# A change to a kernel

A Trainium2 kernel in Tile for eight cores. Each change is traced through the code before it is run; then its result is given, and at the end why.

## The inputs

From the reference program:

~~~python
D_MODEL = 1024
BATCH = 1
SEQ = 1024
DEPTH = 1
CTX_LEN = 256
GRID_W = 64
CHUNK = 128
RET_HEADS = 4
RET_QK_DIM = 128
RET_V_DIM = 128
RET_WIDTH = RET_HEADS * RET_V_DIM
GMLP_GROUPS = 4
GMLP_GROUP_DIM = 128
GMLP_WIDTH = GMLP_GROUPS * GMLP_GROUP_DIM
MIX_WIDTH = RET_WIDTH + GMLP_WIDTH
IN_COLS = 4 * RET_WIDTH + 2 * GMLP_WIDTH
D_FF = 2816
N_MOD = 9
ROPE_BASE = 10000.0
EPS = 1e-6
kernel_name = "hybrid_retention_gmlp_macaron_dit"
_drawn_inputs = setup_float32
def setup_float32(seed: int = 0) -> dict:
    key = jax.random.key(0)
    ks = jax.random.split(key, 20)
    f32 = jnp.float32
    nrm = lambda k, s, sc: jax.random.normal(k, s, f32) * sc
    base_rate = np.log(-np.log(1.0 - 2.0 ** (-5.0 - np.arange(RET_HEADS)))).astype(np.float32)
    ret_decay = jnp.asarray(base_rate)[None, None, :] + nrm(ks[12], (DEPTH, 2, RET_HEADS), 0.05)
    return {
        "x": nrm(ks[0], (BATCH, SEQ, D_MODEL), 1.0),
        "c": nrm(ks[1], (BATCH, D_MODEL), 1.0),
        "ctx": nrm(ks[2], (BATCH, CTX_LEN, D_MODEL), 1.0),
        "c_ctx": nrm(ks[3], (D_MODEL,), 1.0),
        "w_ada": nrm(ks[4], (DEPTH, D_MODEL, N_MOD * D_MODEL), 0.02),
        "b_ada": nrm(ks[5], (DEPTH, N_MOD * D_MODEL), 0.02),
        "norm_g": 1.0 + nrm(ks[6], (DEPTH, 3, D_MODEL), 0.02),
        "ffn1_w1": nrm(ks[7], (DEPTH, D_MODEL, 2 * D_FF), D_MODEL ** -0.5),
        "ffn1_w2": nrm(ks[8], (DEPTH, D_FF, D_MODEL), D_FF ** -0.5),
        "w_in": nrm(ks[9], (DEPTH, D_MODEL, IN_COLS), D_MODEL ** -0.5),
        "ret_decay": ret_decay,
        "gmlp_ws": nrm(ks[10], (DEPTH, GMLP_GROUPS, CHUNK, CHUNK), 0.5 * CHUNK ** -0.5),
        "gmlp_bs": 1.0 + nrm(ks[11], (DEPTH, GMLP_GROUPS, CHUNK), 0.02),
        "w_out": nrm(ks[13], (DEPTH, MIX_WIDTH, D_MODEL), MIX_WIDTH ** -0.5),
        "ffn2_w1": nrm(ks[14], (DEPTH, D_MODEL, 2 * D_FF), D_MODEL ** -0.5),
        "ffn2_w2": nrm(ks[15], (DEPTH, D_FF, D_MODEL), D_FF ** -0.5),
        "final_g": 1.0 + nrm(ks[16], (D_MODEL,), 0.02),
    }
def setup_float32(seed=0):
    import zlib
    import numpy as np
    out = dict(_drawn_inputs(seed))
    spreads = {}
    factors = {}
    for name, (base, spread) in spreads.items():
        noise = np.random.default_rng([zlib.crc32(name.encode()), seed]).standard_normal(out[name].shape)
        drawn = base * np.exp(spread * noise) if base else spread * noise
        out[name] = __import__('jax').numpy.asarray(drawn.astype(out[name].dtype))
    for name, factor in factors.items():
        out[name] = (out[name] * factor).astype(out[name].dtype)
    return out
def setup_inputs():
    return {k: jnp.asarray(v).astype(jnp.bfloat16) for k, v in setup_float32(0).items()}
~~~

## The kernel

This version passes the check below. Parts that the changes do not touch are left out, as marked.

~~~python
import numpy as np
import concourse.tile as tile
from concourse import mybir, bass
from concourse.libnrt import (
    PhysicalAddress,
    TRN2_NUM_CORES_PER_NODE,
    get_dma_mask_from_physical,
    logical_to_physical_core_id,
)
NODE = TRN2_NUM_CORES_PER_NODE
BF = mybir.dt.bfloat16
F32 = mybir.dt.float32
AF = mybir.ActivationFunctionType
OP = mybir.AluOpType
ENG = mybir.EngineType
EPS = 1e-6
KS = 128.0 ** -0.5
GROUP_XOR = {1: 2, 2: 6, 3: 4}
CHUNKS = [2, 3, 3, 3]
PIECES = [((0, 512), (512, 1024)), ((0, 512), (512, 832), (832, 1024))]
MAGIC = float(0x5F3759DF)
I32 = mybir.dt.int32
def input_shard_spec():
    g = ("core_a", "core_b")
    return {
        "x": (None, g, None),
        "ctx": (None, g, None),
        "ffn1_w2": (None, "hbm", None),
        "ffn2_w2": (None, "hbm", None),
    }
# ... lines 31 to 74 left out
def kernel(tc, ins, outs):
    nc = tc.nc
    T = {k: nc.inline_tensor(v, name="tab_" + k) for k, v in _tables().items()}
# ... lines 78 to 90 left out
    ):
        V, A, PE, SP, PL = nc.vector, nc.scalar, nc.tensor, nc.sync, nc.gpsimd
        def mm_tile(dtype=F32, w=512):
            return mmp.tile([128, w], dtype, name="mm", tag="mm")
        def tp_tile(dtype=BF, w=512):
            return stp.tile([128, w], dtype, name="tp", tag="tp")
        def st_tile():
            return stp.tile([128, 512], F32, name="stt", tag="stt")
        mods = [act.tile([128, 8, 2 * nb], F32, name=f"mods{i}") for i, nb in enumerate((2, 3, 4))]
        r1 = [[act.tile([128, 2, w], BF, name=f"r1_{w}_{j}") for j in range(4)] for w in (192, 128)]
        r3 = [[act.tile([128, 4, 128], BF, name=f"r3_{t}_{j}") for j in (0, 1)] for t in (0, 1)]
        rC = [act.tile([128, 512], BF, name=f"rC_{i}") for i in range(3)]
        rS = [act.tile([128, 256], BF, name=f"rS_{i}") for i in range(3)]
        r4 = [[act.tile([128, b - a], BF, name=f"r4_{t}_{a}") for a, b in PIECES[t]] for t in (0, 1)]
        G = [nc.dram_tensor(f"G_{i}", [128, 4, w], BF) for i, w in enumerate((1024, 512, 512))]
        shared = [t[:] for t in mods]
        shared += [t[:] for t in r1[0] + r1[1] + r3[0] + r3[1] + rS + rC + r4[0] + r4[1]] + [t[:, :, :] for t in G]
        craw = cst.tile([16, 128], BF, name="craw")
        A.dma_start(out=craw[0:8, :], in_=ins["c"][0].rearrange("(k p) -> k p", p=128))
        A.dma_start(out=craw[8:16, :], in_=ins["c_ctx"].rearrange("(k p) -> k p", p=128))
        idb = cst.tile([128, 128], BF, name="idb")
# ... lines 112 to 116 left out
        brow = [cst.tile([1, n], BF, name=f"brow{i}") for i, n in enumerate(ada_n)]
        def load(dst, src, after=None):
            i = SP.dma_start(out=dst, in_=src)
            if after is not None:
                tc.add_manual_dep(i.ins, after.ins.name, sync_dep, reason="paced")
        def load_ada(i, after=None):
            n = ada_n[i]
            if wada[i] is None:
                wada[i] = wts.tile([128, 8, 512], BF, name="wada", tag="wada")[:, :, 0:n]
            load(wada[i], w_ada[:, :, bass.ds(sp_pid * n + ada_off[i], n)], after)
        def load_brow(i):
            n = ada_n[i]
            SP.dma_start(
                out=brow[i][:], in_=ins["b_ada"][0:1, bass.ds(sp_pid * n + ada_off[i], n)]
            )
        load_ada(0)
        load_brow(0)
        xt = [act.tile([128, 1024], BF, name=f"xt{t}", tag=f"xp{t}") for t in (0, 1)]
        ct = act.tile([64, 1024], BF, name="ct", tag="ctg8")
# ... lines 136 to 138 left out
        graw = cst.tile([24, 128], BF, name="graw")
        PL.dma_start(out=graw[:], in_=ins["norm_g"][0].rearrange("n (k p) -> (n k) p", p=128))
        ring = [0]
        def slot():
            w = wts.tile([128, 3072], BF, name="wslot", tag=f"slot{ring[0] % 12}")
            ring[0] += 1
            return w
        def load_w1(name, c, after=None):
# ... lines 147 to 161 left out
        def load_w2(name, i, after=None):
            w = slot()[:, 0 : 11 * 256].rearrange("p (k c) -> p k c", k=11)
            load(w, ins[name][0].rearrange("(k p) c -> p k c", p=128)[:, :, i * 256 : (i + 1) * 256], after)
            return w
        epst = cst.tile([128, 1], F32, name="epst")
        V.memset(epst[:], EPS)
        eps4 = cst.tile([128, 1], F32, name="eps4")
        V.memset(eps4[:], 4.0 * EPS)
        oD = cst.tile([128, 1], BF, name="oD")
        V.memset(oD[:], 1.0 / 1024.0)
        ones = cst.tile([128, 128], BF, name="ones")
        V.memset(ones[:], 1.0)
        pt5 = cst.tile([128, 128], BF, name="pt5")
        V.memset(pt5[:], 0.5)
        n_sem = 3 + 8 + 2 + 4 + 5 + 3
        with tc.collective(replica_groups=[list(range(8))], shared_outs=shared, sems=n_sem) as cc:
            sems = list(cc.sems)
            sA, sB1, sB2 = sems[0:3]
            s1, sS, sC, s3, s4, s5 = sems[3:11], sems[11], sems[12], sems[13:17], (sems[17:19], sems[19:22]), sems[22:25]
            def pair_send(dst, src, sem):
                for arm in tc.SwitchCoreId([ENG.Pool], n=NODE):
                    ph = arm.pa.phys
                    pd = PhysicalAddress.from_phys(ph ^ 1)
                    cc.remote_dma(
                        dst, src, remote_sem=sem, pid=pd.pnc, routing_id=pd.rid,
                        dma_engine_mask=get_dma_mask_from_physical(ph, ph ^ 1),
                    )
                cc.wait_inc(sem, 16, acquire=[dst])
            def warm(n, p=None):
                p = p or tp_tile(F32, 128)
                for _ in range(n):
                    PE.matmul(p[:, 0:128], ones[:], ones[:], start=True, stop=True)
            warm(34)
            csl = cst.tile([16, 128], BF, name="csl")
# ... lines 196 to 198 left out
            cT = cst.tile([128, 8, 2], BF, name="cT")
# ... lines 200 to 202 left out
                def __getitem__(self, key):
                    b = key[1]
                    lo = b.start if isinstance(b, slice) else b
                    i = max(n for n in range(3) if first[n] <= lo)
                    v = mods[i][:].rearrange("p r (j s) -> p (r j) s", s=2)
                    b = slice(lo - first[i], b.stop - first[i]) if isinstance(b, slice) else lo - first[i]
                    return v[:, b, key[2]]
            mT = Modulation()
            def ada_steps(i, sem, ps, sent):
                nb = ada_n[i] // 128
                for j in range(nb):
                    if j:
                        yield
                    o, c = slice(2 * j, 2 * j + 2), slice(j * 128, (j + 1) * 128)
                    PE.matmul(ps[:, o], brow[i][:, c], ones[0:1, 0:2], start=True, stop=False)
                    for k in range(8):
                        PE.matmul(ps[:, o], wada[i][:, k, c], cT[:, k, :], start=False, stop=(k == 7))
                mine = cst.tile([128, 8], F32, name="mine", tag="mine")[:, 0 : 2 * nb]
                ev = V.tensor_copy(out=mine, in_=ps[:, 0 : 2 * nb])
                inc = cc.remote_dma_broadcast_einops(mods[i][:], mine, remote_sem=sem, repeat="R p f -> S p R f")
                cc.wait_inc(sem, inc, acquire=[mods[i][:]])
                sent.append(ev)
            def ada_send(i, sem):
                sent = []
                for _ in ada_steps(i, sem, mm_tile(), sent):
                    pass
                return sent[0]
            ev_a = [None]
            def acol(name, n, m):
                a = cst.tile([128, 8, 2], F32, name=name)
                ev_a[0] = V.scalar_tensor_tensor(
                    out=a[:], in0=mT[:, m * 8 : m * 8 + 8, :], scalar=1.0,
                    in1=gT[:, n, :].unsqueeze(2).to_broadcast([128, 8, 2]), op0=OP.add, op1=OP.mult,
                )
                return a
            def rsqrt(src, n, scale=1.0, eps=epst):
                y = wrk.tile([128, 4], F32, name="qy", tag="qy")[:, 0:n]
                A.activation(out=y, in_=src, func=AF.Sqrt, bias=eps[:], scale=scale)
                V.reciprocal(out=y, in_=y)
                return y
            def newton2(src, n):
                x, y, z, t = [wrk.tile([128, 4], F32, name=f"nw{q}", tag=f"nw{q}", bufs=1)[:, 0:n] for q in range(4)]
                V.tensor_scalar(out=x, in0=src, scalar1=EPS, scalar2=None, op0=OP.add)
                PL.tensor_scalar(out=y.bitcast(I32), in0=x.bitcast(I32), scalar1=-0.5, scalar2=MAGIC, op0=OP.mult, op1=OP.add)
                PL.tensor_scalar(out=z, in0=x, scalar1=-0.5, scalar2=None, op0=OP.mult)
                for _ in range(3):
                    for j in range(n):
                        c = slice(j, j + 1)
                        PL.tensor_scalar(out=t[:, c], in0=y[:, c], scalar1=y[:, c], scalar2=z[:, c], op0=OP.mult, op1=OP.mult)
                    for j in range(n):
                        c = slice(j, j + 1)
                        PL.tensor_scalar(out=y[:, c], in0=t[:, c], scalar1=1.5, scalar2=y[:, c], op0=OP.add, op1=OP.mult)
                return y
            def newton_rsqrt(src, scale):
                x = wrk.tile([128, 1], F32, name="nx", tag="nx", bufs=1)
                PL.tensor_scalar(out=x[:], in0=src, scalar1=scale, scalar2=EPS, op0=OP.mult, op1=OP.add)
                y = wrk.tile([128, 1], F32, name="ny", tag="ny")
                PL.tensor_scalar(out=y[:].bitcast(I32), in0=x[:].bitcast(I32), scalar1=-0.5, scalar2=MAGIC, op0=OP.mult, op1=OP.add)
                z = wrk.tile([128, 1], F32, name="nz", tag="nz", bufs=1)
                PL.tensor_scalar(out=z[:], in0=x[:], scalar1=-0.5, scalar2=None, op0=OP.mult)
                t = wrk.tile([128, 1], F32, name="nt", tag="nt", bufs=1)
                for _ in range(3):
                    PL.tensor_scalar(out=t[:], in0=y[:], scalar1=y[:, 0:1], scalar2=z[:, 0:1], op0=OP.mult, op1=OP.mult)
                    PL.tensor_scalar(out=y[:], in0=t[:], scalar1=1.5, scalar2=y[:, 0:1], op0=OP.add, op1=OP.mult)
                return y
            def preload(func):
                z = wrk.tile([128, 1], F32, name="pre", tag="pre")
                A.activation(out=z[:], in_=epst[:], func=func)
            def diagonals(r, n):
                ds = []
                for j in range(n):
                    dgt = wrk.tile([128, 128], BF, name="dgt", tag="dgt")
                    V.tensor_scalar(out=dgt[:], in0=idb[:], scalar1=r[:, j : j + 1], scalar2=None, op0=OP.mult)
                    ds.append(dgt)
                return ds
            def spread(items, n, ps=None, eng=None, lo=0):
                ps = ps or mm_tile()
                for dgt, o, w in items:
                    k = w if dgt is not None else 1
                    PE.matmul(ps[:, o : o + w], ones[0:k, :], (ones if dgt is None else dgt)[0:k, 0:w], start=True, stop=True)
                rf = wrk.tile([128, 322], BF, name="rf", tag="rf", bufs=4)
                if eng is None:
                    A.copy(out=rf[:, lo:n], in_=ps[:, lo:n])
                else:
                    eng.tensor_copy(out=rf[:, lo:n], in_=ps[:, lo:n])
                return rf
# ... lines 289 to 297 left out
            ssx = wrk.tile([128, 4], F32, name="ssx", tag="ssx", bufs=1)
            V.memset(ssx[64:128, 0:1], 1.0)
            def squares(j):
                tile_, m = ((ct, 64), (xt[0], 128), (xt[1], 128))[j]
                jk = wrk.tile([128, 1024], BF, name="f2k", tag="f2k", bufs=4)
                A.activation(out=jk[0:m, :], in_=tile_[:], func=AF.Square, accum_out=ssx[0:m, j : j + 1])
# ... lines 304 to 307 left out
            gT = cst.tile([128, 3, 8], F32, name="gT")
            V.tensor_copy(out=gT[:].rearrange("p n k -> p (n k)"), in_=gtp[:, 0:24])
            xT = [act.tile([128, 2, 320], BF, name="xT", tag=f"xT{j}") for j in range(4)]
            tps = {}
            def turn(ds, fill):
                for d in ds:
                    tps[d] = mm_tile(BF, 320)
                for t in (0, 1):
                    for d in ds:
                        PE.transpose(tps[d][:, 64 + t * 128 : 192 + t * 128], xt[t][:, d * 128 : (d + 1) * 128], idb[:])
                    warm(fill[t])
                for d in ds:
                    PE.transpose(tps[d][:, 0:64], ct[:, d * 128 : (d + 1) * 128], idb[0:64, 0:64])
                    if d < 4:
                        flush(d)
                warm(fill[2])
            def flush(d):
                V.tensor_copy(out=xT[d // 2][:, d % 2], in_=tps[d][:, 0:320])
            turn(range(0, 6), (5, 4, 7))
            turn(range(6, 8), (0, 0, 9))
            def modul(eng, u, h, lo, hi, a, sh, d, c):
                if eng is A:
                    A.activation(
                        out=h[:, lo:hi], in_=u, func=AF.Identity, scale=a[:, d, c : c + 1], bias=mT[:, sh * 8 + d, c : c + 1]
                    )
                else:
                    eng.tensor_scalar(
                        out=h[:, lo:hi], in0=u, scalar1=a[:, d, c : c + 1], scalar2=mT[:, sh * 8 + d, c : c + 1],
                        op0=OP.mult, op1=OP.add,
                    )
            a0 = acol("a0", 0, 1)
            h1 = [act.tile([128, 322], BF, name="hmod", tag=f"h{d}") for d in range(8)]
            for d in range(8):
                PL.tensor_copy(out=h1[d][:, 128:130], in_=mT[:, d, 0:2])
            rxs = wrk.tile([128, 4], F32, name="qy", tag="qy")[:, 0:2]
            A.activation(out=rxs, in_=ssx[:, 0:2], func=AF.Sqrt, bias=epst[:], scale=1.0 / 1024.0)
            def scaled(eng, d):
                for lo, hi, o, c in ((64, 192, 194, 0), (0, 64, 130, 1)):
                    src = xT[d // 2][:, d % 2, lo:hi]
                    if eng is A:
                        A.activation(out=h1[d][:, o : o + hi - lo], in_=src, func=AF.Copy, scale=a0[:, d, c : c + 1])
                    else:
                        V.tensor_scalar(out=h1[d][:, o : o + hi - lo], in0=src, scalar1=a0[:, d, c : c + 1], scalar2=None, op0=OP.mult)
# ... lines 351 to 363 left out
            rx2 = wrk.tile([128, 4], F32, name="qy", tag="qy")[:, 0:1]
# ... lines 365 to 371 left out
            pk = cst.tile([128, 2, 267], F32, name="pk")
            load(pk[:], T["pk"][bass.ds(sp_g, 1), :, :, :].rearrange("g p d c -> p (g d) c"), ev_a[0])
            lgr = cst.tile([128, 2, 2], BF, name="lgr")
            load(lgr[:], ins["ret_decay"][0, :, bass.ds(sp_h * 2, 2)].partition_broadcast(128), ev_a[0])
            ej = act.tile([128, 2, 512], BF, name="ej", tag="ejF0")
            mk = act.tile([128, 512], BF, name="mk", tag="ejF1")
# ... lines 378 to 381 left out
            def decay_steps():
                lg = cst.tile([128, 2, 2], F32, name="lg")
                A.activation(out=lg[:], in_=lgr[:], func=AF.Exp)
                V.tensor_scalar(out=lg[:], in0=lg[:], scalar1=-1.0, scalar2=None, op0=OP.mult)
                E = cst.tile([128, 2, 2, 263], F32, name="E")
                M = [cst.tile([128, 512], BF, name=f"M{hh}") for hh in (0, 1)]
                dg = [act.tile([128, 8, 128], BF, name="dg", tag=f"dg{i}") for i in (0, 1)]
                tabs.update(diags=[], E=E, M=M, dg=dg)
                def diags(hh, dr):
                    ww = E[:, hh, dr, 3:7]
                    V.tensor_tensor(out=ww, in0=ww, in1=pk[:, dr, 263:267], op=OP.mult)
                    i = PL.tensor_tensor(
                        out=dg[hh][:, dr * 4 : dr * 4 + 4], in0=idb[:].unsqueeze(1).to_broadcast([128, 4, 128]),
                        in1=ww.unsqueeze(2).to_broadcast([128, 4, 128]), op=OP.mult,
                    )
                    tc.add_manual_dep(i.ins, ev1.ins.name, sync_dep, reason="paced")
                args = []
                for hh in (0, 1):
                    arg = wrk.tile([128, 512], F32, name="f2k", tag="f2k", bufs=4)
                    if hh:
                        tmp = wrk.tile([128, 512], F32, name="f2k", tag="f2k", bufs=4)
                        PL.tensor_scalar(out=arg[:], in0=ej[:, 0], scalar1=lg[:, 0, 1:2], scalar2=None, op0=OP.mult)
                        PL.tensor_scalar(out=tmp[:], in0=ej[:, 1], scalar1=lg[:, 1, 1:2], scalar2=None, op0=OP.mult)
                        PL.tensor_tensor(out=arg[:], in0=arg[:], in1=tmp[:], op=OP.add)
                    else:
                        V.tensor_scalar(out=arg[:], in0=ej[:, 0], scalar1=lg[:, 0, 0:1], scalar2=None, op0=OP.mult)
                        V.scalar_tensor_tensor(out=arg[:], in0=ej[:, 1], scalar=lg[:, 1, 0:1], in1=arg[:], op0=OP.mult, op1=OP.add)
                    args.append(arg)
                for hh, arg in enumerate(args):
                    ls = [lg[:, dr, hh : hh + 1] for dr in (0, 1)]
                    for dr in (0, 1):
                        l = ls[dr]
                        A.activation(out=E[:, hh, dr], in_=pk[:, dr, 0:263], func=AF.Exp, scale=l)
                        yield
                        if dr:
                            V.tensor_tensor(out=M[hh][:], in0=M[hh][:], in1=mk[:], op=OP.mult)
                        else:
                            A.activation(out=M[hh][:], in_=arg[:], func=AF.Exp)
                        tabs["diags"].append((diags, hh, dr))
                        yield
                V.tensor_scalar(out=E[0:64, :, :, 2], in0=E[0:64, :, :, 2], scalar1=KS, scalar2=None, op0=OP.mult)
            wsT = cst.tile([128, 2, 128], BF, name="wsT")
            def hid_mm(w1, c, b, side, h, lo, hi, p):
                for k in range(8):
                    PE.matmul(
                        p[:, lo:hi], w1[c][side][:, k, b * 128 : (b + 1) * 128], h[k][:, lo:hi], start=(k == 0), stop=(k == 7)
                    )
            unfinished = []
            def finish():
                while unfinished:
                    unfinished.pop()()
            def act_mul(pg, pu, rf, a, b, parts, hd):
                tg = wrk.tile([128, 322], F32, name="tg", tag="tg", bufs=2)
                V.tensor_tensor(out=tg[:, a:b], in0=pg[:, a:b], in1=rf[:, a:b], op=OP.mult)
                sg = wrk.tile([128, 322], BF, name="sg", tag="sg")
                for lo, hi, c, o in parts:
                    A.activation(out=sg[:, lo:hi], in_=tg[:, lo:hi], func=AF.Silu, bias=tg[:, c : c + 1])
                tu = wrk.tile([128, 322], F32, name="tu", tag="tu", bufs=2)
                V.tensor_tensor(out=tu[:, a:b], in0=pu[:, a:b], in1=rf[:, a:b], op=OP.mult)
                finish()
                def rest():
                    for lo, hi, c, o in parts:
                        V.scalar_tensor_tensor(
                            out=hd[:, o : o + hi - lo], in0=tu[:, lo:hi], scalar=tu[:, c : c + 1], in1=sg[:, lo:hi],
                            op0=OP.add, op1=OP.mult,
                        )
                unfinished.append(rest)
            FIRST = (
                (128, 322, ((194, 322, 128, 64), (130, 194, 129, 0))),
                (0, 129, ((0, 128, 128, 192),)),
            )
            hid = [act.tile([128, 320], BF, name="hid", tag=f"hid{k}") for k in range(11)]
            rf1 = []
            def up1(half, c):
                a, z, parts = FIRST[half]
                for b in range(CHUNKS[c]):
                    pg, pu = None if half == 0 and c in (1, 2) and b == 1 else mm_tile(), mm_tile()
                    if not rf1:
                        for k in range(8):
                            for side, p in ((0, pg), (1, pu)):
                                PE.matmul(p[:, a:z], w1a[0][side][:, k, 0:128], h1[k][:, a:z], start=(k == 0), stop=(k == 7))
                        items = ((None, 128, 2), (dgx[0], 130, 64), (dgx[1], 194, 128))
                        rf1.append(spread(items, 322, tp_tile(F32, 512), V, 128))
                    else:
                        if b == 1 and half == 0 and c in (1, 2):
                            pg = ahead
                        else:
                            hid_mm(w1a, c, b, 0, h1, a, z, pg)
                        if b == 0 and half == 0 and c in (1, 2):
                            ahead = mm_tile()
                            hid_mm(w1a, c, 1, 0, h1, a, z, ahead)
                        hid_mm(w1a, c, b, 1, h1, a, z, pu)
                    act_mul(pg, pu, rf1[half], a, z, parts, hid[sum(CHUNKS[:c]) + b])
                    yield
            def run(g):
                for _ in g:
                    pass
            for c in (0, 1):
                run(up1(0, c))
            V.reciprocal(out=rx2, in_=rx2)
            dgx2 = diagonals(rx2, 1)[0]
            third = up1(0, 2)
            next(third)
            rf1.append(spread(((dgx2, 0, 128), (None, 128, 1)), 129, tp_tile(F32, 512), V))
            ev_b = []
            ada1 = ada_steps(1, sB1, st_tile(), ev_b)
            next(third)
            next(ada1)
            run(third)
            run(ada1)
            filler = up1(1, 0)
            next(filler)
            ev_b = ev_b[0]
            w2a += [load_w2("ffn1_w2", i, ev_b) for i in (2, 3)]
            rope = cst.tile([128, 2, 6, 64], F32, name="rope")
            load(rope[:], T["rope"][bass.ds(sp_g * 256, 256), :, :, :].rearrange("(t p) q a f -> p t (q a) f", p=128))
            wsr = cst.tile([128, 2, 128], BF, name="wsr")
            load(wsr[:], ins["gmlp_ws"][0, bass.ds(sp_h * 2, 2), :, :].rearrange("g p q -> p g q"))
            bsr = cst.tile([1, 2, 2, 128], BF, name="bsr")
            for t in (0, 1):
                load(bsr[:, :, t, :], ins["gmlp_bs"][0:1, bass.ds(sp_h * 2, 2), :])
            fgr = cst.tile([128, 1024], BF, name="fgr")
            run(up1(0, 3))
            run(filler)
            finish()
            gm2 = cst.tile([128, 8, 2], F32, name="gm2")
            V.tensor_scalar(out=gm2[:], in0=mT[:, 16:24, :], scalar1=0.5, scalar2=None, op0=OP.mult)
            a1 = acol("a1", 1, 4)
            steps = decay_steps()
            next(steps)
            E, M, dg = (tabs[k] for k in ("E", "M", "dg"))
            x1 = [act.tile([128, 2, 320], BF, name=f"x1_{j}") for j in range(4)]
            sq1 = [wrk.tile([128, 2, 320], BF, name="sq", tag="sq", bufs=4) for j in range(4)]
            halves = ((0, 192, ((64, 192, 0), (0, 64, 1))), (192, 320, ((192, 320, 0),)))
            snd1, evd = {}, {}
            def down(half, d):
                lo, hi, parts = halves[half]
                n = hi - lo
                p = mm_tile()
                for k in range(11):
                    PE.matmul(
                        p[:, 0:n], w2a[d // 2][:, k, (d % 2) * 128 : (d % 2 + 1) * 128], hid[k][:, lo:hi],
                        start=(k == 0), stop=(k == 10),
                    )
                j = d // 2
                if d % 2 == 0:
                    snd1[j] = wrk.tile([128, 384], BF, name="snd", tag=f"snd{j}", bufs=1)[:, 0 : 2 * n].rearrange("p (a w) -> p a w", a=2)
                s = snd1[j]
                for l, h, c in parts:
                    if (d == 7 or c == 0) and (half == 0 or d % 2):
                        ev = V.tensor_scalar(
                            out=s[:, d % 2, l - lo : h - lo], in0=p[:, l - lo : h - lo], scalar1=gm2[:, d, c : c + 1], scalar2=None, op0=OP.mult
                        )
                    else:
                        ev = A.activation(out=s[:, d % 2, l - lo : h - lo], in_=p[:, l - lo : h - lo], func=AF.Copy, scale=gm2[:, d, c : c + 1])
                evd[half, d] = ev
                if d % 2:
                    pair_send(r1[half][j][:].rearrange("p a w -> p (a w)"), s.rearrange("p a w -> p (a w)"), s1[4 * half + j])
                    if half == 0:
                        own(half, j)
            def own(half, j):
                lo, hi, _ = halves[half]
                V.tensor_tensor(out=x1[j][:, :, lo:hi], in0=xT[j][:, :, lo:hi], in1=snd1[j], op=OP.add)
            def post(half, j):
                lo, hi, _ = halves[half]
                ev = V.tensor_tensor(out=x1[j][:, :, lo:hi], in0=x1[j][:, :, lo:hi], in1=r1[half][j][:], op=OP.add)
                xs = x1[j][:, :, lo:hi]
                if j % 2:
                    V.tensor_tensor(out=sq1[j][:, :, lo:hi], in0=xs, in1=xs, op=OP.mult)
                else:
                    A.activation(out=sq1[j][:, :, lo:hi], in_=xs, func=AF.Square)
                return ev
            u2 = [act.tile([128, 2, 320], BF, name="u2", tag=f"x2{j // 2}{j % 2}") for j in range(4)]
            def norm1(half, rf):
                lo, hi, parts = halves[half]
                n = hi - lo
                def scale(j):
                    V.tensor_tensor(
                        out=u2[j][:, :, lo:hi], in0=x1[j][:, :, lo:hi], in1=rf[:, 0:n].unsqueeze(1).to_broadcast([128, 2, n]), op=OP.mult
                    )
                def shift(j):
                    l, h, c = parts[0]
                    for d in (2 * j, 2 * j + 1):
                        modul(A if d % 2 else V, u2[j][:, d % 2, l:h], h2[d], l, h, a1, 3, d, c)
                scale(0)
                for j in (1, 2, 3):
                    scale(j)
                    shift(j - 1)
                shift(3)
            def norm1_ctx(ds):
                l, h, c = halves[0][2][1]
                for d in ds:
                    modul(V, u2[d // 2][:, d % 2, l:h], h2[d], l, h, a1, 3, d, c)
            def stat1(st, col, lo):
                for d in range(8):
                    PE.matmul(st[:, col : col + 1], sq1[d // 2][:, d % 2, lo : lo + 128], oD[:], start=(d == 0), stop=(d == 7))
            for d in range(8):
                down(0, d)
                for _ in range(2 if d < 2 else 1 if d < 6 else 0):
                    next(steps, None)
                if d == 1:
                    load_ada(2, after=evd[0, 1])
                if d == 7:
                    preload(AF.Silu)
            w_in = ins["w_in"][0].rearrange("(k p) c -> p k c", p=128)
            wk, wv, wq, wvg, wg, wu = [slot()[:, 0:2048].rearrange("p (k c) -> p k c", k=8) for _ in range(6)]
            for dst, src in ((wk, 1), (wv, 2), (wq, 0), (wvg, 5), (wg, 3), (wu, 4)):
                load(dst, w_in[:, :, bass.ds(sp_h * 256 + src * 512, 256)], evd[0, 7])
            wout = [slot()[:, 0:2048].rearrange("p (b c) -> p b c", b=2) for _ in (0, 1)]
            for s_ in (0, 1):
                load(wout[s_], ins["w_out"][0][bass.ds(sp_h * 256 + s_ * 512, 256), :].rearrange("(b p) c -> p b c", p=128), evd[0, 7])
            ada2 = ada_steps(2, sB2, st_tile(), [])
            for c in (1, 2, 3):
                for b, _ in enumerate(up1(1, c)):
                    n = sum(CHUNKS[1:c]) + b
                    if n == 3:
                        tp = tp_tile(w=256)
                        for gg in (0, 1):
                            PE.transpose(tp[:, gg * 128 : gg * 128 + 128], wsr[:, gg, :], idb[:])
                        V.tensor_copy(out=wsT[:].rearrange("p g q -> p (g q)"), in_=tp[:, 0:256])
                    if n in (2, 3, 4, 5):
                        next(ada2, None)
                    if n == 6:
                        st1 = st_tile()
                        stat1(st1, 0, 0)
                        stat1(st1, 1, 64)
                        rA = newton2(st1[:, 0:2], 2)
                    if 2 <= n < 6:
                        post(0, n - 2)
            finish()
            preload(AF.Sqrt)
            dgA = diagonals(rA, 2)
            h2 = [act.tile([128, 322], BF, name="hmod", tag=f"h{d}") for d in range(8)]
            for d in range(8):
                down(1, d)
                if d == 1:
                    norm1(0, spread(((dgA[0], 0, 64), (dgA[1], 64, 128)), 192))
                if d in (2, 4, 6):
                    own(1, d // 2 - 1)
                if d in (3, 5):
                    post(1, d // 2 - 1)
            norm1_ctx(range(0, 4))
            own(1, 3)
            post(1, 2)
            ev1 = post(1, 3)
            norm1_ctx(range(4, 8))
            w1b = [load_w1("ffn2_w1", c, ev1) for c in (0, 1)]
            dgG = act.tile([128, 8, 128], BF, name="dgG")
            for f, *a in tabs["diags"]:
                f(*a)
            i = PL.tensor_tensor(
                out=dgG[:], in0=idb[:].unsqueeze(1).to_broadcast([128, 8, 128]), in1=mT[:, 64:72, 0:1].to_broadcast([128, 8, 128]), op=OP.mult,
            )
            tc.add_manual_dep(i.ins, ev1.ins.name, sync_dep, reason="paced")
            kzc = act.tile([64, 4, 128], BF, name="kzc")
            vc = act.tile([64, 256], BF, name="vc")
            def project_ctx(i, w, pc):
                for k in range(8):
                    PE.matmul(pc[0:64, i * 256 : (i + 1) * 256], h2[k][:, 0:64], w[:, k, :], start=(k == 0), stop=(k == 7))
            def ctx_done(pc):
                for e in range(4):
                    hh = e // 2
                    A.activation(
                        out=kzc[:, e], in_=pc[0:64, hh * 128 : (hh + 1) * 128], func=AF.Copy, scale=E[0:64, hh, e % 2, 2:3]
                    )
                A.copy(out=vc[:], in_=pc[0:64, 256:512])
            vt, gv, kz, sgt = [], [], [], []
            qkT = act.tile([128, 4, 256], BF, name="qkT", tag="ejF0")
            kr = [act.tile([128, 4, 128], BF, name="kr", tag=f"kp0{t}") for t in (0, 1)]
            def proj_mm(t, p, lo, w):
                for k in range(8):
                    PE.matmul(
                        p[:, lo : lo + 256], h2[k][:, 64 + t * 128 : 192 + t * 128], w[:, k, :], start=(k == 0), stop=(k == 7)
                    )
            def project_kq(t):
                p1 = mm_tile()
                proj_mm(t, p1, 256, wk)
                proj_mm(t, p1, 0, wq)
                return p1
            def project_v(t):
                p2 = mm_tile()
                proj_mm(t, p2, 0, wv)
                return p2
            def keep_v(t, p2):
                v = act.tile([128, 256], BF, name="v", tag=f"xT{t}")
                A.copy(out=v[:], in_=p2[:, 0:256])
                vt.append(v)
            rot = [wrk.tile([128, 4, 2, 64], BF, name="b1k", tag="b1k", bufs=4) for _ in (0, 1)]
            def rotate(t, p1, qk):
                rA, rB = rot
                pv = p1[:].rearrange("p (q a f) -> p q a f", q=4, a=2)
                sl = slice(2 * qk, 2 * qk + 2)
                tb = [rope[:, t, 3 * qk + i].unsqueeze(1) for i in range(3)]
                V.tensor_tensor(
                    out=rA[:, sl].rearrange("p q a f -> p (q a) f"), in0=pv[:, sl].rearrange("p q a f -> p (q a) f"),
                    in1=tb[0].to_broadcast([128, 4, 64]), op=OP.mult,
                )
                V.tensor_tensor(out=rB[:, sl, 0], in0=pv[:, sl, 1], in1=tb[1].to_broadcast([128, 2, 64]), op=OP.mult)
                V.tensor_tensor(out=rB[:, sl, 1], in0=pv[:, sl, 0], in1=tb[2].to_broadcast([128, 2, 64]), op=OP.mult)
                V.tensor_tensor(
                    out=kr[t][:, sl].rearrange("p q f -> p (q f)"), in0=rA[:, sl].rearrange("p q a f -> p (q a f)"),
                    in1=rB[:, sl].rearrange("p q a f -> p (q a f)"), op=OP.add,
                )
                if qk:
                    z = act.tile([128, 4, 128], BF, name="kz", tag=f"kp1{t}")
                    for e in range(4):
                        zs = E[:, e // 2, e % 2, t : t + 1]
                        if e == 3 and t == 0 or e in (1, 2) and t:
                            A.activation(out=z[:, e], in_=kr[t][:, 2 + e // 2], func=AF.Copy, scale=zs)
                        elif e == (3 if t else 0):
                            PL.tensor_scalar(out=z[:, e], in0=kr[t][:, 2 + e // 2], scalar1=zs, scalar2=None, op0=OP.mult)
                        else:
                            V.tensor_scalar(out=z[:, e], in0=kr[t][:, 2 + e // 2], scalar1=zs, scalar2=None, op0=OP.mult)
                    kz.append(z)
            def project_rest(t):
                p3 = mm_tile()
                proj_mm(t, p3, 0, wg)
                if t:
                    own_state()
                    transposes(1)
                proj_mm(t, p3, 256, wvg)
                s = act.tile([128, 256], BF, name="sgt", tag=f"xT{2 + t}")
                g = act.tile([128, 256], F32, name="gv", tag=f"gs0{t}")
                sgt.append(s)
                gv.append(g)
                return p3
            def gates(t, p3):
                th = wrk.tile([128, 512], BF, name="b1k", tag="b1k", bufs=4)[:, 0:256]
                ev = A.activation(out=th, in_=p3[:, 0:256], func=AF.Tanh, scale=0.5)
                A.activation(out=gv[t][:], in_=p3[:, 256:512], func=AF.Gelu_apprx_tanh)
                if t == 0:
                    yield
                V.scalar_tensor_tensor(out=sgt[t][:], in0=th, scalar=1.0, in1=p3[:, 0:256], op0=OP.add, op1=OP.mult)
                yield ev
            st6 = wrk.tile([128, 4, 6], F32, name="st6", tag="st6", bufs=1)
            mv = wrk.tile([128, 4, 2], F32, name="mv", tag="mv", bufs=1)
            def moments(t):
                for gg in (0, 1):
                    V.bn_stats(out=st6[:, 2 * t + gg], in_=gv[t][:, gg * 128 : (gg + 1) * 128])
                for gg in (0, 1):
                    V.bn_aggr(out=mv[:, 2 * t + gg], in_=st6[:, 2 * t + gg])
            def transposes(t):
                tp = tp_tile(w=512)
                for q in range(4):
                    PE.transpose(tp[:, q * 128 : (q + 1) * 128], kr[t][:, q, :], idb[:])
                V.tensor_copy(out=qkT[:, :, t * 128 : (t + 1) * 128], in_=tp[:].rearrange("p (q f) -> p q f", q=4))
            def state_send(src, recv, sem):
                for arm in tc.SwitchCoreId([ENG.Pool], n=2 * NODE):
                    ph = arm.pa.phys
                    g = arm.logical % 8 // 2
                    for d in (1, 2, 3):
                        to = ph ^ GROUP_XOR[d]
                        pd = PhysicalAddress.from_phys(to)
                        cc.remote_dma(
                            recv[d - 1][:], src(0 if g ^ d > g else 1), remote_sem=sem, pid=pd.pnc, routing_id=pd.rid,
                            dma_engine_mask=get_dma_mask_from_physical(ph, to),
                        )
                cc.wait_inc(sem, 32, acquire=[t[:] for t in recv])
            def own_state():
                STx = act.tile([128, 2, 2, 128], BF, name="STx", tag="xp0")
                pA = mm_tile()
                for e in range(4):
                    hs = slice((e // 2) * 128, (e // 2 + 1) * 128)
                    o = (e % 2 * 2 + e // 2) * 128
                    for t in (0, 1):
                        PE.matmul(pA[:, o : o + 128], kz[t][:, e], vt[t][:, hs], start=(t == 0), stop=(t == 1))
                A.copy(out=STx[:].rearrange("p a b f -> p (a b f)"), in_=pA[:])
                state_send(lambda dr: STx[:, dr].rearrange("p b f -> p (b f)"), rS, sS)
            pk0 = project_kq(0)
            pv0 = project_v(0)
            st1c = st_tile()
            stat1(st1c, 0, 192)
            dgB = diagonals(rsqrt(st1c[:, 0:1], 1), 1)
            keep_v(0, pv0)
            pc = mm_tile()
            project_ctx(0, wk, pc)
            rfB = spread(((dgB[0], 0, 128),), 128)
            norm1(1, rfB)
            project_ctx(1, wv, pc)
            ctx_done(pc)
            rotate(0, pk0, 1)
            preload(AF.Gelu_apprx_tanh)
            rotate(0, pk0, 0)
            gate0 = gates(0, project_rest(0))
            next(gate0)
            pk1 = project_kq(1)
            STc = act.tile([128, 512], BF, name="STc", tag="xp1")
            pC = mm_tile()
            for e in range(4):
                hs = slice((e // 2) * 128, (e // 2 + 1) * 128)
                PE.matmul(pC[:, e * 128 : (e + 1) * 128], kzc[:, e], vc[:, hs], start=True, stop=True)
            A.copy(out=STc[:], in_=pC[:])
            state_send(lambda dr: STc[:], rC, sC)
            transposes(0)
            keep_v(1, project_v(1))
            rotate(1, pk1, 1)
            rotate(1, pk1, 0)
            next(gate0)
            def mid(i):
                return act.tile([128, 256], BF, name="mid", tag=f"hid{i}")
            p3 = project_rest(1)
            moments(0)
            cs = act.tile([128, 512], BF, name="cs")
            V.tensor_tensor(out=cs[:], in0=STc[:], in1=rC[0][:], op=OP.add)
            V.tensor_tensor(out=cs[:], in0=cs[:], in1=rC[1][:], op=OP.add)
            V.tensor_tensor(out=cs[:], in0=cs[:], in1=rC[2][:], op=OP.add)
            (ev2,) = gates(1, p3)
            qx = act.tile([128, 2, 2, 256], BF, name="qx", tag="ejF1")
            sc = []
            for hh in (0, 1):
                p = mm_tile()
                for jt in (0, 1):
                    PE.matmul(
                        p[:, jt * 256 : (jt + 1) * 256], qkT[:, 2 + hh, jt * 128 : (jt + 1) * 128], qkT[:, hh], start=True, stop=True
                    )
                s = act.tile([128, 512], BF, name="sc", tag=f"gs1{hh}")
                V.tensor_tensor(out=s[:], in0=p[:], in1=M[hh][:], op=OP.mult)
                sc.append(s)
            moments(1)
            for hh in (0, 1):
                for dr in (0, 1):
                    PL.tensor_tensor(out=qx[:, hh, dr], in0=qkT[:, hh], in1=E[:, hh, dr, 7:263], op=OP.mult)
            w1b += [load_w1("ffn2_w1", 2, ev2)]
            uT = []
            for b in (0, 1):
                p = mm_tile()
                for k in range(8):
                    PE.matmul(p[:, 0:256], wu[:, k, b * 128 : (b + 1) * 128], h2[k][:, 64:320], start=(k == 0), stop=(k == 7))
                o = mid(b)
# ... lines 811 to 819 left out
            Sb = act.tile([128, 4, 128], BF, name="Sb")
# ... lines 821 to 834 left out
            for t in (0, 1):
# ... lines 836 to 843 left out
                py.append(p)
            warm(5, st_tile())
            for t in (0, 1):
                ts = slice(t * 128, (t + 1) * 128)
# ... lines 848 to 851 left out
            def readout(t):
                ss = wrk.tile([128, 2], F32, name="ss", tag="ss")
                for hh in (0, 1):
                    jk = wrk.tile([128, 512], BF, name="b1k", tag="b1k", bufs=4)
# ... lines 856 to 867 left out
            for gg in (0, 1):
# ... lines 869 to 872 left out
                if gg == 0:
                    warm(5, st_tile())
                for t in (0, 1):
                    PE.matmul(p[:, t * 128 : (t + 1) * 128], vn[t][:, gs], wsT[:, gg], start=False, stop=(t == 1))
# ... lines 877 to 883 left out
            def outproj_mm(t, i, srcs, first, last):
                ts = slice(t * 128, (t + 1) * 128)
                for dd in range(4):
                    d = i * 4 + dd
                    for n, o in enumerate(srcs):
                        PE.matmul(
                            po[t, i][:, dd * 128 : (dd + 1) * 128], wout[o // 2][:, o % 2, d * 128 : (d + 1) * 128], mix[o][:, ts],
                            start=(first and dd == 0 and n == 0), stop=(last and dd == 3 and n == len(srcs) - 1),
                        )
            def outproj_gmlp(t):
                for i in (0, 1):
                    po[t, i] = mm_tile()
                    outproj_mm(t, i, (2, 3), True, False)
            mix[0], mix[1] = mixR
            def flip(t):
                ts = slice(t * 128, (t + 1) * 128)
                tp = tp_tile(w=256)
                for hh in (0, 1):
                    hs = slice(hh * 128, (hh + 1) * 128)
                    PE.transpose(tp[:, hs], ms[t][:, hs], idb[:])
                for hh in (0, 1):
                    V.tensor_copy(out=mixR[hh][:, ts], in_=tp[:, hh * 128 : (hh + 1) * 128])
            x2 = [[act.tile([128, 4, 128], BF, name="x2", tag=f"x2{t}{i}") for i in (0, 1)] for t in (0, 1)]
            ev3 = []
            def outproj(t, i):
                outproj_mm(t, i, (0, 1), False, True)
                s = wrk.tile([128, 512], BF, name="b1k", tag="b1k", bufs=4)[:].rearrange("p (a w) -> p a w", a=4)
# ... lines 911 to 923 left out
            def own2(t, i, s):
                for j in (0, 1):
                    V.tensor_tensor(
                        out=x2[t][i][:, 2 * j : 2 * j + 2], in0=x1[i * 2 + j][:, :, 64 + t * 128 : 192 + t * 128],
                        in1=s[:, 2 * j : 2 * j + 2], op=OP.add,
                    )
            h3 = [act.tile([128, 322], BF, name="hmod", tag=f"h{d}") for d in range(8)]
            sq2 = {}
            def post2(t, i):
                ts = slice(t * 129, t * 129 + 128)
                ev = V.tensor_tensor(out=x2[t][i][:], in0=x2[t][i][:], in1=r3[t][i][:], op=OP.add)
                for dd in range(4):
                    d = i * 4 + dd
                    (PL if t else V).tensor_scalar(out=h3[d][:, ts], in0=x2[t][i][:, dd], scalar1=a2[:, d, 0:1], scalar2=None, op0=OP.mult)
                q = wrk.tile([128, 640], BF, name="sq", tag="sq", bufs=4)[:, 0:512].rearrange("p (a w) -> p a w", a=4)
                A.activation(out=q, in_=x2[t][i][:], func=AF.Square)
                sq2[t, i] = q
                return ev
            for d in range(8):
                PL.tensor_copy(out=h3[d][:, 128:129], in_=mT[:, 48 + d, 0:1])
            g8 = act.tile([128, 1024], BF, name="g8", tag="ctg8")
            warm(5, st_tile())
            outproj_gmlp(0)
            flip(0)
            warm(4, st_tile())
            so = outproj(0, 0), outproj(0, 1)
            outproj_gmlp(1)
            flip(1)
            warm(6, st_tile())
            own2(0, 0, so[0])
            own2(0, 1, so[1])
# ... lines 955 to 959 left out
            own2(1, 1, so[1])
            warm(6, st_tile())
            st2 = st_tile()
            def gate_rows(i):
                p = tp_tile(F32, 512)
                PE.matmul(p[:], pt5[:], dgG[:, i * 4 : i * 4 + 4].rearrange("p a f -> p (a f)"), start=True, stop=True)
                A.copy(out=g8[:, i * 512 : (i + 1) * 512], in_=p[:])
# ... lines 967 to 969 left out
            hid2 = [act.tile([128, 320], BF, name="hid", tag=f"hid{k}") for k in range(11)]
            rf2 = {}
            SECOND = ((0, 129, ((0, 128, 128, 0),)), (128, 257, ((129, 257, 128, 128),)))
            def stat2(t):
                for d in range(8):
                    PE.matmul(st2[:, t : t + 1], sq2[t, d // 4][:, d % 4], oD[:], start=(d == 0), stop=(d == 7))
                if t == 0:
                    return diagonals(rsqrt(st2[:, 0:1], 1), 1)[0]
                sv = wrk.tile([128, 1], F32, name="sv", tag="sv")
                V.tensor_copy(out=sv[:], in_=st2[:, 1:2])
                return newton_rsqrt(sv[:], 1.0)
            def spread2(t, dgt):
                items = ((dgt, 0, 128), (None, 128, 1)) if t == 0 else ((None, 128, 1), (dgt, 129, 128))
                rf2[t] = spread(items, 129 if t == 0 else 257, tp_tile(F32, 512), V, 128 * t)
# ... lines 984 to 1002 left out
            def flat(t, i):
                tp = tp_tile(w=512)
                for d in range(4):
                    PE.transpose(tp[:, d * 128 : (d + 1) * 128], x2[t][i][:, d], idb[:])
                if i == 0:
                    x2t[t] = act.tile([128, 1024], BF, name="x2t", tag=f"ejF{t}")
                A.copy(out=x2t[t][:, i * 512 : (i + 1) * 512], in_=tp[:])
            yall = wts.tile([128, 2, 1024], F32, name="yall", tag="wada")
            staged = []
            def down2(t, i):
# ... lines 1013 to 1023 left out
                P = act.tile([128, n], BF, name="P", tag=("kp00", "kp01", "kp10", "kp11", "P4")[t * 2 + i])
# ... lines 1025 to 1027 left out
            def residual(t, i, P):
                lo, hi = PIECES[t][i]
                V.tensor_tensor(out=yall[:, t, lo:hi], in0=P[:], in1=x2t[t][:, lo:hi], op=OP.add)
            sums = {}
            def final(t, i):
                lo, hi = PIECES[t][i]
                n = hi - lo
                if i == 0:
                    sums[t] = wrk.tile([128, 4], F32, name="ss4", tag="ss4")
                V.tensor_tensor(out=yall[:, t, lo:hi], in0=yall[:, t, lo:hi], in1=r4[t][i][:], op=OP.add)
                if i == 2:
                    part = wrk.tile([128, 1], F32, name="part", tag="sm", bufs=2)
# ... lines 1040 to 1042 left out
                jk = wrk.tile([128, 512], BF, name="b1k", tag="b1k", bufs=4)
                A.activation(out=jk[:, 0:n], in_=yall[:, t, lo:hi], func=AF.Square, accum_out=sums[t][:, i : i + 1])
            def final_scale(t):
                if t == 0:
                    sm = wrk.tile([128, 1], F32, name="sm", tag="sm", bufs=2)
                    V.tensor_tensor(out=sm[:], in0=sums[t][:, 0:1], in1=sums[t][:, 1:2], op=OP.add)
                    return newton_rsqrt(sm[:], 1.0 / 1024.0)
                return rsqrt(sums[t][:, 2:3], 1, 1.0 / 1024.0, sums["rest"])
            def final_out(rt):
                F = act.tile([128, 1024], BF, name="F", tag="xp0")
                for i in (1, 0):
                    hs = slice(i * 512, i * 512 + 512)
                    V.scalar_tensor_tensor(out=F[:, hs], in0=yall[:, 0, hs], scalar=rt[:, 0:1], in1=fgr[:, hs], op0=OP.mult, op1=OP.mult)
                store(0, F)
                output(0, 0, 0, 512)
            def gained(i):
                yf = wrk.tile([128, 512], F32, name="f2k", tag="f2k", bufs=4)[:, 0:256]
                hs = slice(i * 512, i * 512 + 256)
                PL.tensor_tensor(out=yf, in0=yall[:, 1, hs], in1=fgr[:, hs], op=OP.mult)
                return yf
            def final_half(i, rt, yf):
                F = act.tile([128, 512], BF, name="Fh", tag=("xp1", "ctg8")[i])
                A.activation(out=F[:, 0:256], in_=yf, func=AF.Copy, scale=rt[:, 0:1])
                hs = slice(i * 512 + 256, i * 512 + 512)
                V.scalar_tensor_tensor(out=F[:, 256:512], in0=yall[:, 1, hs], scalar=rt[:, 0:1], in1=fgr[:, hs], op0=OP.mult, op1=OP.mult)
                store(1 + i, F)
                output(1 + i, 1, i * 512, i * 512 + 512, i * 512)
# ... lines 1070 to 1083 left out
            def output(n, t, lo, hi, off=0, after=None):
                i = SP.dma_start(
                    out=out[0].rearrange("(g two p) c -> two p g c", two=2, p=128)[t][:, :, lo:hi],
                    in_=G[n][:, :, lo - off : hi - off], cond=(sp_pid == 0), cond_hint=True,
                )
                if after is not None:
                    tc.add_manual_dep(i.ins, after.ins.name, sync_dep, reason="paced")
# ... lines 1091 to 1107 left out
            P = down2(0, 0)
            residual(0, 0, P)
            spread2(1, dg2)
            P = down2(0, 1)
# ... lines 1112 to 1124 left out
            P = [down2(1, 0)]
# ... lines 1126 to 1140 left out
~~~

## The check

Each version is built for the chip and then run in the instruction-level simulator with its race detector on. The run must end, and the outputs must be finite and agree with the reference within bounds. A version can fail by a data race, a semaphore race, a deadlock, NaN or inf, wrong values, a read of memory that it has not written, or a refusal by the build. The simulator fills memory that was never written with NaN and refuses most reads of bytes that still belong to an earlier tile. Tile gives a tile its slot at its first write; tiles of one tag take their slots in the order in which the code first writes them, while other ready work may be reordered; a deadlock over slots is found when the kernel is built. The race detector takes semaphore waits and drains, with what follows from them, as order. Queue order serves between TensorE's matmuls and transposes, except in the row-tile case below; on another engine it does not order a compute instruction's write after an earlier compute instruction's read, whatever the distance. It also counts as data races, when nothing orders them, two engines on one PSUM bank and 32-partition quadrant, reads included; two matmuls from different row tiles of one tiling mode into one bank and quadrant; and two Pool instructions in which different Q7 cores both read or both write the same 16 partitions, the cores being counted from each operand's start partition. A wait on an engine's compute instruction covers its earlier compute instructions. Most reads of SBUF or PSUM bytes last written under another tensor's name are refused, padding included.

## Change 1, to the kernel above

~~~diff
--- before.py
+++ after.py
@@ -590,7 +590,8 @@
             wout = [slot()[:, 0:2048].rearrange("p (b c) -> p b c", b=2) for _ in (0, 1)]
             for s_ in (0, 1):
                 load(wout[s_], ins["w_out"][0][bass.ds(sp_h * 256 + s_ * 512, 256), :].rearrange("(b p) c -> p b c", p=128), evd[0, 7])
-            ada2 = ada_steps(2, sB2, st_tile(), [])
+            st1 = st_tile()
+            ada2 = ada_steps(2, sB2, st1, [])
             for c in (1, 2, 3):
                 for b, _ in enumerate(up1(1, c)):
                     n = sum(CHUNKS[1:c]) + b
@@ -599,15 +600,15 @@
                         for gg in (0, 1):
                             PE.transpose(tp[:, gg * 128 : gg * 128 + 128], wsr[:, gg, :], idb[:])
                         V.tensor_copy(out=wsT[:].rearrange("p g q -> p (g q)"), in_=tp[:, 0:256])
-                    if n in (2, 3, 4, 5):
-                        next(ada2, None)
-                    if n == 6:
-                        st1 = st_tile()
-                        stat1(st1, 0, 0)
-                        stat1(st1, 1, 64)
-                        rA = newton2(st1[:, 0:2], 2)
-                    if 2 <= n < 6:
-                        post(0, n - 2)
+                    if n in (2, 3, 4):
+                        next(ada2)
+                    if n == 5:
+                        stat1(st1, 16, 0)
+                        stat1(st1, 17, 64)
+                        rA = newton2(st1[:, 16:18], 2)
+                    if 1 <= n < 5:
+                        post(0, n - 1)
+            run(ada2)
             finish()
             preload(AF.Sqrt)
             dgA = diagonals(rA, 2)
~~~

### Trace

1. The diff, hunk by hunk.
   - `st1 = st_tile()` now comes before the loop, and `ada_steps(2, sB2, st1, [])` uses it as `ps`. The PSUM tag `stt` gets one tile fewer.
   - `next(ada2)` runs at n = 2, 3, 4 with no default; formerly it ran at 2, 3, 4, 5.
   - The `stat1` calls move from n = 6 to n = 5 and from columns 0, 1 to columns 16, 17 of the shared tile. `newton2` reads `st1[:, 16:18]`.
   - `post(0, j)` moves one trip earlier, to n = 1..4.
   - `run(ada2)` after the loop drains the generator: the last matmuls, the copy `mine`, the broadcast and the wait on `sB2`.

2. Does the generator end inside a bare `next`? The `mods` tiles have `2 * nb` columns with `nb` in (2, 3, 4), so `ada_n[2]` is 512 and nb = 4. `if j: yield` yields before j = 1, 2 and 3.
   - First next: j = 0 matmuls, stops before j = 1.
   - Second next: j = 1, stops before j = 2.
   - Third next: j = 2, stops before j = 3.
   
   Three yields serve three calls, so no StopIteration escapes. `run(ada2)` then does j = 3, the evacuation and the send. `for _ in g` takes the end quietly.

3. Loop trips. `CHUNKS[1:]` is 3, 3, 3, so n goes 0..8, each value once.
   - n = 1: post(0, 0).
   - n = 2: ada j = 0, post(0, 1).
   - n = 3: wsT transposes, ada j = 1, post(0, 2).
   - n = 4: ada j = 2, post(0, 3).
   - n = 5: both `stat1` calls and `newton2`.
   - n = 8: nothing extra.

   All four `sq1` tiles are therefore written before `stat1` reads them.

4. Which bytes of `sq1` are read? `stat1(st1, 16, 0)` reads columns 0:128 and `stat1(st1, 17, 64)` reads 64:192. `post(0, j)` works on `halves[0]`, that is 0:192, and writes `sq1[j][:, :, 0:192]`. Both tiles of d = 0..7 map to `sq1[d // 2][:, d % 2]`, all written. No unwritten column is touched.

5. Does `post` at n = 1 come too early for its inputs? It needs `x1[0][:, :, 0:192]`, written by `own(0, 0)` after `down(0, 1)`, and `r1[0][0]`, received under `cc.wait_inc(sem, 16, acquire=[dst])` in `pair_send`. Both stand before the loop. The partner's send also stands in its `down(0, d)` loop and needs nothing from this loop, so an earlier wait lengthens a stall but closes no cycle between cores.

6. Shared bank, written bits. Tile `st1` is 128 × 512 F32: 2 KiB, one bank. Ada uses columns 2j..2j+1, so 0..7 in all; the statistics use 16 and 17. The Trainium skill's PSUM page says a `first_mm` clears bits over the whole bank in the quadrants written but leaves the data. Is any group open when another starts?
   - j = 2 finishes with `stop=(k == 7)` at n = 4.
   - Column 16 runs d = 0..7 and closes, then column 17 does the same at n = 5.
   - j = 3 starts with the `brow` matmul after the loop.

   The groups stand one after another in TensorE order within one tile. Column 0..5 data outlives the later starts, because only bits are cleared; nothing accumulates into those columns again. Values stay right.

7. Could the scheduler put j = 3 between the `stat1` matmuls? They touch the same bank of one tensor, and two TensorE writes there keep their queue order. A K = 1 `brow` matmul following a K = 128 matmul into this bank also occurs between j = 0 and j = 1, and the check's row-tile rule concerns tiles of one tiling mode. The shape of the sequence adds no new pairing.

8. PSUM collision between engines. `newton2` opens with `V.tensor_scalar(out=x, in0=src, ...)`, VectorE reading columns 16:18. The next TensorE write into the bank is j = 3. The columns are disjoint, so would a byte-wise dependency miss it? Tile orders same-bank accesses of two engines within one tensor by bank, so j = 3 waits for that read. The next VectorE read is `V.tensor_copy(out=mine, in_=ps[:, 0 : 2 * nb])`, which follows the j = 3 writes it reads. The skill's rule to guard by bank × quadrant is met.

9. Legality of the new operands: `st1[:, 16:18]` starts at byte 64 of the bank, 4-byte aligned, and is the only PSUM input of its VectorE instruction. The Pool instructions of `newton2` take only the SBUF tiles x, y, z, t. GpSimd has no PSUM operand.

10. Tag `stt`. Old order of first writes: ada1's tile, ada2's tile, st1, st1c. New order: ada1's tile, st1, st1c. The first write of `st1` is j = 0 at n = 2. `st1c` is written after `pk0` and `pv0`, and needs at most the release of `st1`, whose last reader is the `mine` copy. That copy depends on j = 3, which needs `wada[2]`, `brow[2]` and `cT`, none of which comes from later code. No slot cycle follows, even with one buffer.

11. Late broadcast: who reads `mods[2]`? It holds modulation rows 40..71, after 16 and 24 rows in `mods[0]` and `mods[1]`. `norm1` uses `a1` (rows 32..39) and shift 24..31, both in `mods[1]`. The first printed reader is `dgG` with `mT[:, 64:72, 0:1]`, after the `down(1, d)` loop and so after `run(ada2)`, whose `cc.wait_inc(sem, inc, acquire=[mods[i][:]])` guards it. Rows 48..55 for `h3` come later still. The deferred tail changes no reader's side of the wait.

12. Pool order. The `newton2` Pool instructions now precede the broadcast. They need this core's statistics, which need the partner's half-0 send, already issued before the loop there. Every core still issues its broadcast before any consumer waits, and `sB2` gets the same one increment set and one wait.

13. Other lifetimes. `wada[2]` is held until j = 3; the later user of tag `wada` is `yall`, far after. `nw0`..`nw3` and `mine` keep the same sequence of users. `rA` is made before `diagonals(rA, 2)`. `unfinished` is still emptied by `finish()` before `down(1, 0)` reads `hid`.

14. Weighing. No fault was met. The riskiest new access is the VectorE read of `st1[:, 16:18]` beside the pending j = 3 start in the same bank. The shared tile closes it: same-bank ordering across engines, with all earlier groups closed by `stop`. The forecast is a pass.

Verdict before the run: it passes the check (chance of passing: 93 in 100).

### Result

The version passed the check.

## Why change 1 passed

A near version deadlocked:

~~~text
concourse.bass_interp.DeadlockException: Deadlock detected!
Tile stt_1721 (needed by I-1722, InstMatmult from kernel.py::577) is waiting for a slot of tag 'stt' (without tag= or offset=, a tile's tag is its name) of pool 'st' (bufs=1); all of that tag's slots are held by stt_1532.
Tile wslot_1528 (needed by I-1530, InstDMACopy from kernel.py::119) is waiting for a slot of tag 'slot6' of pool 'wts' (bufs=1); all of that tag's slots are held by wslot_256.
If the tiles on a line above must be live at the same time, raise bufs= for their tag or give some of them another tag.
[cut]
~~~

From that version to this one:

~~~diff
--- before.py
+++ after.py
@@ -591,5 +591,6 @@
             for s_ in (0, 1):
                 load(wout[s_], ins["w_out"][0][bass.ds(sp_h * 256 + s_ * 512, 256), :].rearrange("(b p) c -> p b c", p=128), evd[0, 7])
-            ada2 = ada_steps(2, sB2, st_tile(), [])
+            st1 = st_tile()
+            ada2 = ada_steps(2, sB2, st1, [])
             for c in (1, 2, 3):
                 for b, _ in enumerate(up1(1, c)):
@@ -603,8 +604,7 @@
                         next(ada2)
                     if n == 5:
-                        st1 = st_tile()
-                        stat1(st1, 0, 0)
-                        stat1(st1, 1, 64)
-                        rA = newton2(st1[:, 0:2], 2)
+                        stat1(st1, 16, 0)
+                        stat1(st1, 17, 64)
+                        rA = newton2(st1[:, 16:18], 2)
                     if 1 <= n < 5:
                         post(0, n - 1)
~~~

The riskiest place is tag `stt`, whose pool `st` has `bufs=1` by the message. `ada2` is now stepped only at n = 2, 3, 4, so its j = 3 group and the copy `ev = V.tensor_copy(out=mine, in_=ps[:, 0 : 2 * nb])` come in `run(ada2)`, after the statistics of n = 5. The ada tile is therefore still live when `stat1` writes.

The near version kept `st1 = st_tile()` under `if n == 5:`. Its message says `stt_1721`, needed by InstMatmult I-1722, waits while `stt_1532` holds the only slot. Line 577, counted back from the diff's line 590, is the matmul of `stat1`, and `stt_1532` is numbered just after the weight load I-1530, where `ada2` takes its tile: the holder's release needs j = 3, which stands behind that matmul in TensorE order. The `slot6` line is likely a consequence, a weight load waiting for readers further back in that queue.

Here `st1 = st_tile()` feeds both `ada_steps(2, sB2, st1, [])` and `stat1(st1, 16, 0)`, so no second slot is asked for. Ada uses columns 0..7, the statistics 16 and 17. The groups follow one another, and by the Trainium skill's PSUM page a `first_mm` clears bits, not data, so the finished columns survive. The slot rule comes from the message, and the order of use from the code.

On a chip. No chip run of this version is shown, and a pass in the simulator leaves that open.

The trace in hindsight. The forecast was right. Step 10 decided it: with one shared tile the first writes of `stt` run ada1's tile, `st1`, `st1c`, and no cycle arises "even with one buffer", which the message's `bufs=1` makes the actual case. Steps 6 and 8 close the risk that sharing brings: groups one after another on disjoint columns, and same-bank order against the VectorE read. 

Step 2 reaches 512 from `mods` because the definition of `ada_n` is left out. The pass settles, for the simulator, the collision doubt of step 8 and the row-tile doubt of step 7.

To carry over. When a generator that accumulates into a PSUM tile is left suspended across other matmuls and TensorE keeps the order of the code, check whether those matmuls first-write another tile of the same tag: with one slot, the suspended tile's last reader has to come before that write, or the two tiles need another slot or tag, or both can share one tile on disjoint columns, as here with groups that do not interleave.
